# A change to a kernel

A Trainium2 kernel in raw Bass. Each change is traced through the code before it is run; then its result is given, and at the end why.

## The inputs

From the reference program:

~~~python
D_MODEL = 1024
BATCH = 1
SEQ = 512
DEPTH = 2
RG_WIDTH = D_MODEL // 2
RG_BLOCKS = 8
RG_BLOCK = RG_WIDTH // RG_BLOCKS
CONV_WIDTH = 4
RG_C = 8.0
GLA_HEADS = 4
GLA_VDIM = D_MODEL // 2
GLA_KDIM = GLA_VDIM // 2
GLA_HK = GLA_KDIM // GLA_HEADS
GLA_HV = GLA_VDIM // GLA_HEADS
GLA_LOWRANK = 16
GLA_GATE_TAU = 16.0
GLA_CHUNK = 64
EVEN_IN = 2 * RG_WIDTH + 2 * GLA_KDIM + 2 * GLA_VDIM + GLA_LOWRANK
MIX_WIDTH = RG_WIDTH + GLA_VDIM
FOX_HEADS = 16
FOX_HD = D_MODEL // FOX_HEADS
FOX_BLOCK = 128
ODD_IN = 4 * D_MODEL + FOX_HEADS
D_FF = 4 * D_MODEL
N_EVEN = (DEPTH + 1) // 2
N_ODD = DEPTH // 2
ALPHA = (2 * DEPTH) ** 0.25
BETA = (8 * DEPTH) ** -0.25
LN_EPS = 1e-5
RMS_EPS = 1e-6
HEAD_DIM = 64
ATTN_SCALE = HEAD_DIM ** -0.5
ROPE_THETA = 10000.0
Q_BLOCK = 128
NEG_INF = -1e30
NORM_EPS = 1e-6
A_HEADS = D_MODEL // (4 * HEAD_DIM)
A_KV_HEADS = max(1, A_HEADS // 2)
A_WINDOW = 128
B_HEADS = D_MODEL // (4 * HEAD_DIM)
B_KV_HEADS = 1
CMP_STRIDE = 16
SLC_LEN = 64
def setup_inputs(seed=0):
    out = dict(first_inputs(seed))
    for name, value in second_inputs(seed + 1).items():
        if name != "x":
            out[name + "_2"] = value
    return out
def setup_inputs(seed=0):
    import zlib
    import numpy as np
    out = dict(_drawn_inputs(seed))
    spreads = {}
    factors = {'ev_conv_b': 3.51,
     'ev_rg_ba': 54.325,
     'ev_rg_bx': 37.568,
     'ev_gla_w_up': 3.088,
     'ev_gla_b_up': 8.0,
     'ev_gla_norm_g': 6.621,
     'od_b_f': 37.488,
     'od_q_norm_g': 8.0,
     'od_k_norm_g': 8.0,
     'mlp_b1': 3.945,
     'mlp_b2': 2.772,
     'ada_b_2': 3.769,
     'attn_sinks_2': 8.0,
     'cmp_k_w1_2': 4.316,
     'cmp_k_w2_2': 4.387,
     'cmp_pe_k_2': 8.0,
     'cmp_pe_v_2': 8.0,
     'gdn_norm_2': 2.7}
    for name, (base, spread) in spreads.items():
        noise = np.random.default_rng([zlib.crc32(name.encode()), seed]).standard_normal(out[name].shape)
        drawn = base * np.exp(spread * noise) if base else spread * noise
        out[name] = jnp.asarray(drawn.astype(out[name].dtype))
    for name, factor in factors.items():
        out[name] = (out[name] * factor).astype(out[name].dtype)
    return out
~~~

## The kernel

This version passes the check below. Parts that the changes do not touch are left out, as marked.

~~~python
import collections
import numpy as np
import concourse.bass as bass
from concourse import mybir
from concourse.alu_op_type import AluOpType as ALU
P = 128
D = 1024
T = 512
KT = D // P
NTB = T // P
RING = 4
NSPLIT = 3
# ... lines 13 to 23 left out
FOX_H = 16
L2 = 2
FF2 = 2816
FF2_T = FF2 // P
HALF = 16
# ... lines 29 to 35 left out
        self.at, self.n = {}, 0
# ... lines 37 to 39 left out
CONST = Columns([("ident", 128), ("ones", 128), ("mean", 128), ("mean4", 128), ("one64", 128), ("mean64", 128), ("tri", 128),
# ... lines 41 to 123 left out
        for n, key in enumerate(keys):
# ... lines 125 to 133 left out
        for half in range(2):
# ... lines 135 to 150 left out
    for half in range(2):
# ... lines 152 to 181 left out
    for key in panel_keys():
# ... lines 183 to 185 left out
def compression_weights(i):
    first = np.stack([[panels_of(np.asarray(i[name][l])) for name in ("cmp_k_w1_2", "cmp_v_w1_2")] for l in range(L2)])
# ... lines 188 to 208 left out
def panel_keys():
    def with_ada(panels, a, b):
        out, n = [], len(panels)
        for i, key in enumerate(panels):
# ... lines 213 to 217 left out
        for half in range(2):
# ... lines 219 to 221 left out
    def ffn(l):
# ... lines 223 to 234 left out
    keys = []
# ... lines 236 to 248 left out
class Ledger:
    def __init__(self, nc, table):
        self.nc, self.table, self.made, self.sems, self.value = nc, table, {}, {}, {}
# ... lines 252 to 256 left out
    def step(self, name, by=1):
        sem = self.sem(name)
        self.value[name] += by
        return sem, by
    def mark(self, name, *event, by=1):
        sem = self.sem(name)
        self.value[name] += by
        self.also(name, *event)
        return sem, by
    def also(self, name, *event):
        assert event not in self.made, event
        self.made[event] = (name, self.value[name])
    def last(self, name):
        return self.sem(name), self.value[name]
    def at(self, *event):
        if not self.table:
            return self.sem("unknown"), 1
        name, value = self.table[event]
        return self.sem(name), value
def build(nc, io, table):
    ev = Ledger(nc, table)
    at, mark, step, last = ev.at, ev.mark, ev.step, ev.last
    v, s, g, pe, sp = nc.vector, nc.scalar, nc.gpsimd, nc.tensor, nc.sync
    B = [nc.alloc_psum_tensor(f"bank{k}", [P, 512], F32) for k in range(8)]
    KEYS = panel_keys()
    PANELS = {}
    for n, key in enumerate(KEYS):
        PANELS.setdefault(key, []).append(n)
    def sb(name, shape, dt=F32):
        return nc.alloc_sbuf_tensor(name, shape, dt)
    def sb_alias(name, base_after, shape, dt):
        return nc.alloc_sbuf_tensor_at(name, shape, dt, offset=base_after - 4 * int(np.prod(shape[1:])))
    X = sb("residual", [P, KT, T])
    U = sb("work", [P, KT, T])
    UHI = sb_alias("in_high", nc.sbuf_base, [P, KT, T], F32R)
# ... lines 292 to 297 stand in the diff
    WHI = sb("weights_high", [P, NSPLIT, KT * P], F32R)
    W2HI = sb_alias("work_3", nc.sbuf_base, [P, NSPLIT, KT * P], F32)
    WLO = sb("weights_low", [P, NSPLIT, KT * P], F32R)
    W2LO = sb_alias("work_4", nc.sbuf_base, [P, NSPLIT, KT * P], F32)
    C = sb("constants", [P, CONST.n])
    V1 = sb("vectors1", [P, VEC1.n])
    V2 = sb("vectors2", [P, L2 * VEC2.n])
    MODS = sb("modulations", [P, N_ADA])
    GAINS = sb("gains_of_layer", [P, L2 * 16])
    SC = sb("silu_c", [P, D])
    COL = sb("columns", [P, 256])
    PB = sb("probs", [P, 3, T])
    PT = sb("probs_T", [P, 2, T])
    TMP = sb("tmp", [P, 2, T + 3])
    def const(name, rows=P):
        c, w = CONST.at[name]
        return C[0:rows, c:c + w]
# ... lines 315 to 321 left out
    ident, ones = const("ident"), const("ones")
    EPS = {1e-5: const("eps")[:, 0:1], 1e-6: const("eps")[:, 1:2]}
    R = TMP[:, 0, 0:T]
# ... lines 325 to 333 left out
    half = lambda z: slice(64 * z, 64 * z + 64)
    wide = lambda a, n=4: H[:, a:a + n, :].rearrange("p a t -> p (a t)")
    u = lambda k: U[:, k, :]
    mix = lambda k: M[:, k, :]
    u_split = lambda k: (UHI[:, k, :], ULO[:, k, :])
    h_split = lambda k: (HSPLIT[:, 0, k, :], HSPLIT[:, 1, k, :])
    STAGE = 16
    landed = [nc.alloc_semaphore(f"panel_landed_{k}") for k in range(RING)]
# ... lines 342 to 346 left out
    def ahead(key):
        turn = split_turn[PANELS[key][-1]]
        i = turn + NSPLIT - 1
        for l in range(L2):
            if turn < hyb_turn(l):
                i = min(i, hyb_turn(l))
        return split_panels[min(i, len(split_panels) - 1)] + 1
# ... lines 354 to 395 left out
    hid = PT[:, 1, 0:4 * 32].rearrange("p (w m n) -> p w m n", w=2, m=2)
    kcmp, vcmp = H[:, CMP, 0:N_CMP], H[0:N_CMP, CMP, 64:128]
    hyb_mod = lambda l, n: MODS[:, 96 + 48 * l + 8 * n:104 + 48 * l + 8 * n]
    mix_gain = lambda l: GAINS[:, 16 * l:16 * l + 8]
    ffn_gain = lambda l: GAINS[:, 16 * l + 8:16 * l + 16]
    UT, KDEC = 4, 8
    PMB, ATL, XM, XTM, PM, KBG, VBT, EG = range(8)
    CMPM = M[:, 0:4, :].rearrange("p (n h) t -> p n (h t)", h=2)
# ... lines 404 to 409 stand in the diff
    gb_ = lambda h: (B[1], B[7])[h % 2]
    def split_tile(l, ahead_, h):
# ... lines 412 to 438 left out
    def hyb_items(l):
        items = []
        add, mul, c0 = const("cmp_add"), const("cmp_mul"), CONST.at["band"][0]
# ... lines 442 to 487 left out
    LATE = (0, 1, 2, 4, 5, 6, 7, 3)
    cols_half = lambda g: slice(256 * g, 256 * g + 256)
# ... lines 490 to 495 stand in the diff
        return PB[:, ROPES.index((key[0], *key[2:])) % 3, :]
    def hidden_ready(event, n, k, a=0):
        return (*event, a + n - 2) if k == 0 else (*event, a + n - 1) if k == n - 1 else None
    def tensor_program():
        turns = []
        def take(n):
            pe.wait_ge(landed[n % RING], 16 * (n // RING + 1))
            return ring[:, n % RING, :].rearrange("p (k c) -> p k c", k=KT)
        def gemm_bank(key):
            turns.append(key)
            bank_of[key] = B[len(turns) % 2]
            if len(turns) > 2:
                pe.wait_ge(*at("evicted", turns[-3]))
# ... lines 509 to 525 left out
        def gemm(key, x, ktiles=KT, ready=None, idle=0):
            bank = gemm_bank(key)
            busy(bank, idle)
            k = 0
            for n in PANELS[key]:
                z = split_turn[n] % NSPLIT
                pe.wait_ge(*at("low", n))
                for j in range(min(KT, ktiles - k)):
                    if ready is not None and ready(k) is not None:
                        pe.wait_ge(*at(*ready(k)))
                    cols = slice(j * P, j * P + P)
                    high, low = x(k)
                    pe.matmul(bank[:, :], WHI[:, z, cols], high, start=(k == 0), stop=False)
                    pe.matmul(bank[:, :], WHI[:, z, cols], low, start=False, stop=False)
                    ins = pe.matmul(bank[:, :], WLO[:, z, cols], high, start=False, stop=(k == ktiles - 1))
                    k += 1
                ins.then_inc(*mark("panels_used", "used", n))
            ev.also("panels_used", "gemm", key)
        def gemm_some(key, a, b, ready=None):
# ... lines 545 to 561 left out
        def gemm_pair(keys, x, ready, between=lambda k: None, idle=5):
            banks, used = [gemm_bank(keys[0])], [PANELS[key][0] for key in keys]
            busy(banks[0], idle)
            banks.append(gemm_bank(keys[1]))
            for n in used:
                pe.wait_ge(*at("low", n))
            for k in range(KT + 2):
                between(k)
                for bank, n, j in zip(banks, used, (k, k - 2)):
                    if not 0 <= j < KT:
                        continue
                    if j == k:
                        pe.wait_ge(*at(*ready(k)))
                    z, cols = split_turn[n] % NSPLIT, slice(j * P, j * P + P)
                    high, low = x(j)
                    pe.matmul(bank[:, :], WHI[:, z, cols], high, start=(j == 0), stop=False)
                    pe.matmul(bank[:, :], WHI[:, z, cols], low, start=False, stop=False)
                    ins = pe.matmul(bank[:, :], WLO[:, z, cols], high, start=False, stop=(j == KT - 1))
                    if j == KT - 1:
                        ins.then_inc(*mark("panels_used", "used", n))
                        ev.also("panels_used", "gemm", keys[used.index(n)])
        def gemm_tok(name, panels, per, width, event, banks, between=lambda i: None):
# ... lines 584 to 597 left out
        def gemm_eight():
# ... lines 599 to 612 left out
                ins.then_inc(*mark("panels_used", "used", n))
            for key in (("q", 0), ("q", 1), ("k", 0), ("k", 1)):
                ev.also("panels_used", "gemm", key)
# ... lines 616 to 625 stand in the diff
        def ln_shift(i):
            pe.wait_ge(*at("ln_sum4", i))
            ins = pe.matmul(B[2][:, :], const("mean4"), LN_SUM, start=True, stop=True)
# ... lines 629 to 644 left out
        def project(key, i, ready, first=0, x=u_split):
# ... lines 646 to 654 left out
        def mlp(l, i):
            for half in range(2):
                if half == 0:
                    gemm_pair([("up", l, 0, 0), ("up", l, 0, 1)], u_split, lambda k: ("norm_out", "ln", i - 1, k),
                              idle=10 if i == 3 else 5)
# ... lines 660 to 665 left out
        def even():
# ... lines 667 to 698 left out
            for h in range(4):
                hp, ho = h // 2, 64 * (h % 2)
                for c in range(8):
                    o, col = 64 * (c % 2), (c // 2) * P + hp * 64
# ... lines 703 to 705 left out
            for c in range(8):
                o, b = 64 * (c % 2), c // 2
                for h in range(4):
                    hp, ho = h // 2, 64 * (h % 2)
                    col = kv_col(c, hp)
# ... lines 711 to 790 left out
        def fox():
# ... lines 792 to 824 left out
            def out_free(d):
                if d % 4 == 0:
                    if d == 0:
                        pe.wait_ge(*at("fv_out", 1, NTB - 1))
                    if d >= 8:
# ... lines 830 to 836 stand in the diff
                    n = 16 * (m // GH) + GH * b + m % GH
                    for y in range(2):
                        ins = pe.matmul(B[6][half(y), n:n + 1], PB[:, m % 3, chunk(2 * b + y)], ones[:, 0:1],
                                        start=True, stop=True)
                ins.then_inc(*mark("tensor_hybrid", "l2_sum", l, m))
            def compress(which, m):
# ... lines 843 to 849 left out
                        ins = pe.matmul(B[2 + m][half(y), 0:N_CMP], CMPW[:, kk // KT, kk % KT, half(y)], x[:, kk, :],
                                        start=(kk == 0), stop=(kk == 15))
# ... lines 852 to 860 stand in the diff
            z(0)
            pe.wait_ge(*at("gcol", l))
            pe.wait_ge(*at("tok_out", l, NTB - 1))
            pe.matmul(B[7][:, 0:16], const("tri"), gcol, start=True, stop=True)
            pe.matmul(B[7][:, 16:32], const("one64"), gcol, start=True, stop=True)
            for h in range(GH):
                for b in range(NTB):
                    n = 32 + 8 * h + 2 * b
                    for y in range(2):
                        ins = pe.matmul(B[7][half(y), n:n + 2], c4(gcol)[:, b, h:h + 1].broadcast_to([P, 64]),
# ... lines 871 to 907 left out
            for h in range(2):
                pe.wait_ge(*at("gdn_rms", l, h))
# ... lines 910 to 930 stand in the diff
                    pe.wait_ge(*at("cmp_done", l))
            def fill(d, part):
                if (d, part) in STEPS:
                    delta_step(l, *STEPS[d, part])
                if part == "behind the product" and STEPS.get((d, 0), ("",))[0] == "scan":
                    delta_step(l, "decayed", STEPS[d, 0][1])
                for h in NORM_HEADS.get((d, part), ()):
                    pe.wait_ge(*at("gdn_square", l, 1))
                    ins = pe.matmul(norm_bank(h)[:, :], ones, U[:, 4 + h, :], start=True, stop=True)
# ... lines 940 to 1095 left out
    def vector_program():
# ... lines 1097 to 1109 left out
        def prepare(upto):
            nonlocal prepared
            while prepared < upto:
                n = prepared
                prepared += 1
                if KEYS[n][0] == "ada":
                    modulation(n, KEYS[n][1])
                elif n in split_turn:
                    low(n)
        def softplus_neg(sem, out, x, tmp, event):
# ... lines 1120 to 1122 left out
            v.tensor_tensor(out, tmp, out, ALU.subtract).then_inc(*mark(sem, "softplus_neg", event))
            v.wait_ge(*last(sem))
        def conv4(sem, src, tile, wcol, bias, event):
            v.tensor_scalar(tile, src[:, 0:T], wcol(0), bias, ALU.mult,
                            ALU.add if bias is not None else ALU.bypass).then_inc(*step(sem))
            for j in range(1, 4):
# ... lines 1129 to 1144 stand in the diff
            v.scalar_tensor_tensor(X[:, m, :], X[:, m, :], ALPHA, TMP[:, m % 2, 0:T], ALU.mult,
                                   ALU.add).then_inc(*mark("residual", *event))
        def gated(key, m, gcol_, event):
            prepare(ahead(key))
            v.wait_ge(*at("gemm", key))
            v.scalar_tensor_tensor(X[:, m, :], B_of(key)[:, :], gcol_[:, m:m + 1], X[:, m, :], ALU.mult,
                                   ALU.add).then_inc(*mark("residual", "evicted", key))
            ev.also("residual", *event)
        def ln_sum4(i, m):
            if 1 <= m <= 3:
                v.wait_ge(*at("res", i, m))
                v.tensor_tensor(LN_SUM, X[:, 0, :] if m == 1 else LN_SUM, X[:, m, :], ALU.add).then_inc(
# ... lines 1157 to 1186 left out
        def layer_norm(i, gcol_, bcol, mod):
# ... lines 1188 to 1193 left out
                    v.tensor_tensor(LN_VAR, B[3][:, :], LN_REST, ALU.subtract).then_inc(*mark("vector_norm", "ln_v", i))
# ... lines 1195 to 1197 left out
            if mod is not None:
                v.wait_ge(*last("modulations"))
                v.tensor_tensor(LNG, gcol_, mod[:, 8:16], ALU.mult).then_inc(*step("modulations"))
                v.tensor_tensor(LNS, bcol, mod[:, 8:16], ALU.mult).then_inc(*step("modulations"))
                v.wait_ge(*last("modulations"))
                v.tensor_tensor(LNS, LNS, mod[:, 0:8], ALU.add).then_inc(*mark("modulations", "ln_shift", i))
                v.tensor_scalar(RB, bcol, ALPHA, None, ALU.mult).then_inc(*mark("modulations", "res_bias", i))
                v.wait_ge(*last("modulations"))
            v.wait_ge(*at("ln_r", i))
            v.wait_ge(*at("ln_centre", i, KT - 1))
            if mod is not None:
                norm_split(("ln", i), lambda k: LNG[:, k:k + 1], lambda k: LNS[:, k:k + 1], ln_root(i))
# ... lines 1210 to 1212 left out
            if i == 3:
                for k in range(KT):
                    v.wait_ge(*at("x_square", "in", 0, k))
                    v.tensor_scalar(X[:, k, :], X[:, k, :], bcol[:, k:k + 1], None, ALU.add).then_inc(
                        *mark("vector_norm", "ln_x", 3, k))
# ... lines 1218 to 1224 stand in the diff
                                       ALU.subtract).then_inc(*mark("vector_norm", "norm_out", *event, k))
            for k in range(KT):
                if ready is not None:
                    v.wait_ge(*at(*ready, k))
                v.scalar_tensor_tensor(H[:, STAGE + k, :], X[:, k, :], gain(k), root, ALU.mult, ALU.mult).then_inc(
# ... lines 1230 to 1235 stand in the diff
            norm_split(event, lambda k: gain[:, k:k + 1], lambda k: shift[:, k:k + 1], R,
                       ("ln_x", 3) if event == ("mix", 0) else None)
        def input_low(k, src, high, event):
            v.wait_ge(*at(*high))
            v.tensor_tensor(ULO[:, k, :], src, UHI[:, k, :].bitcast(F32), ALU.subtract).then_inc(
                *mark("vector_norm", *event))
        def hidden_low(at_, tmp, high, event):
            v.wait_ge(*at(*high))
            v.tensor_tensor(HSPLIT[:, 1, at_, :], tmp, HSPLIT[:, 0, at_, :].bitcast(F32), ALU.subtract).then_inc(
                *mark("vector_mlp", *event))
        def mlp(l, i, mod):
            for half in range(2):
                for j in range(HALF):
# ... lines 1249 to 1251 left out
                    v.wait_ge(*at("evicted", key))
                    v.tensor_tensor(h, h, h, ALU.mult).then_inc(*mark("vector_mlp", "up_square", l, half, j))
# ... lines 1254 to 1262 left out
                    v.tensor_tensor(gb, gb, RB, ALU.add).then_inc(*mark("modulations", "mlp_gate", l))
# ... lines 1264 to 1296 left out
        def even():
# ... lines 1298 to 1364 left out
            for c in range(7):
                v.wait_ge(*last(sem))
                for hp in range(2):
                    col = kv_col(c, hp)
# ... lines 1369 to 1462 left out
        def fox():
            sem = "vector_fox"
            z, tmp = TMP[0:FOX_H, 0, 0:T], TMP[0:FOX_H, 1, 0:T]
            prepare(ahead(("fl",)))
            softplus_neg(sem, H[0:FOX_H, 30, :], z, tmp, "fl")
            v.tensor_tensor_scan(NF, const("ones", FOX_H)[:, 0:1].broadcast_to([FOX_H, T]), H[0:FOX_H, 30, :], 0.0,
                                 ALU.mult, ALU.add).then_inc(*mark(sem, "forget"))
# ... lines 1470 to 1483 left out
            def bias(i):
# ... lines 1485 to 1501 left out
            def end(d):
# ... lines 1503 to 1508 left out
            paired_attention(("fox",), fox_items(), FOX_PROBS, [B[4], B[5]], FOX_SLOTS, bias, fill, end)
            for k in (KT - 2, KT - 1):
                input_low(k, M[:, k, :], ("fox_high", k), ("fox_low", k))
        def gains(l, n, name, dst):
            v.wait_ge(*at("vec2", l))
            v.wait_ge(*last("modulations"))
            v.tensor_tensor(dst, hyb_mod(l, n), vec2(l, name), ALU.mult).then_inc(*mark("modulations", "gains", l, n))
        def hybrid(l):
# ... lines 1517 to 1523 stand in the diff
                v.tensor_tensor(rope_rot(key), rope_rot(key), const("sin"), ALU.mult).then_inc(*step(sem))
                v.tensor_tensor(dst, rope_raw(key), const("cos"), ALU.mult).then_inc(*step(sem))
                v.wait_ge(*last(sem))
                v.tensor_tensor(dst, dst, rope_rot(key), ALU.add).then_inc(*mark(sem, "rope", key))
            def conv(m):
                prepare(ahead(("conv", l, m)))
                v.wait_ge(*at("evicted", ("conv", l, m)))
                conv4(sem, TMP[:, m % 2, :], H[:, m, :], lambda j: vec2(l, "conv_w", 12 * j + m, 12 * j + m + 1), None,
# ... lines 1532 to 1534 left out
            def windows(which, src, pos):
                x, base = H[:, XK + which, 0:16 * N_CMP], M[:, src, :]
                v.wait_ge(*at("evicted", (("kc", "vc")[which], l)))
                for jp in range(16):
                    v.tensor_scalar(x[:, jp * N_CMP:(jp + 1) * N_CMP], base[:, 2 * jp:2 * jp + 16 * (N_CMP - 1) + 1:16],
                                    vec2(l, pos, jp, jp + 1), None, ALU.add).then_inc(
# ... lines 1541 to 1592 left out
                v.wait_ge(*at("causal"))
            attention_and_delta(l)
            input_low(3, M[:, 3, :], ("hyb_high", l, 3), ("hyb_low", l, 3))
# ... lines 1596 to 1611 stand in the diff
                        *mark("vector_mlp", "evicted", ("gup", l, j)))
# ... lines 1613 to 1621 stand in the diff
                    delta_columns(l, part)
                if (d, part) in STEPS:
                    delta_step(l, *STEPS[d, part])
# ... lines 1625 to 1662 left out
        def delta_step(l, name, *which):
            sem = "vector_gdn"
            col = lambda a, h: c4(a)[:, :, h:h + 1].broadcast_to([P, NTB, P])
# ... lines 1666 to 1771 left out
        v.tensor_scalar(scales, scales, 1.0, None, ALU.add).then_inc(*step("modulations"))
        scales = V1[:, c0 + 96:c0 + 192].rearrange("p (s x) -> p s x", x=24)[:, :, 8:16]
        v.tensor_scalar(scales, scales, 1.0, None, ALU.add).then_inc(*step("modulations"))
# ... lines 1775 to 1799 left out
    def scalar_program():
# ... lines 1801 to 1807 left out
        def prepare(upto):
            nonlocal prepared
            while prepared < upto:
                n = prepared
                prepared += 1
                if n in split_turn:
                    high(n)
        def evict(key, dst, func=ACT.Copy, view=lambda z: z, **kw):
# ... lines 1816 to 1835 left out
        def inv_sqrt(sem, bank, eps, out, event, scale=1.0, key=None):
            s.activation(out, bank[:, :], ACT.Ln, bias=EPS[eps], scale=scale).then_inc(
                *(step(sem) if key is None else mark(sem, "evicted", key)))
            s.wait_ge(*last(sem))
            s.activation(out, out, ACT.Exp, scale=-0.5).then_inc(*mark(sem, *event))
        def residual(key, m, gcol_, bias, before):
# ... lines 1842 to 1845 left out
            tmp = TMP[:, m % 2, 0:T]
# ... lines 1847 to 1868 left out
        def layer_norm(i, bcol, mod):
            sem = "scalar_norm"
            if i == 0:
# ... lines 1872 to 1875 left out
                inv_sqrt(sem, B[3], 1e-5, ln_root(i), ("ln_r", i))
            else:
# ... lines 1878 to 1881 left out
                s.wait_ge(*at("ln_v", i))
                inv_sqrt(sem, LN_VAR, 1e-5, ln_root(i), ("ln_r", i))
# ... lines 1884 to 1887 left out
            for k in range(KT):
                s.wait_ge(*at("ln_norm", i, k))
                s.activation(H[:, 24 + k, :], X[:, k, :], ACT.Square, bias=bcol[:, k:k + 1]).then_inc(
                    *mark(sem, "x_square", "in", 0, k))
        def norm_high(event, shift):
            for k in range(KT):
# ... lines 1894 to 1902 stand in the diff
            s.activation(HSPLIT[:, 0, at_, :], tmp, ACT.Copy).then_inc(*mark("scalar_mlp", *event))
        def mlp(l, i, mod):
            for half in range(2):
                for j in range(HALF):
                    h = TMP[:, j % 2, 0:T]
                    if j > 1:
                        s.wait_ge(*at("up_low", l, half, j - 2))
                    b1 = 32 * l + HALF * half + j
                    evict(("up", l, half, j), h, ACT.Relu, bias=vec1("mlp_b1", b1, b1 + 1))
# ... lines 1912 to 1923 left out
        def even():
# ... lines 1925 to 1946 left out
            def gate(half):
                for m in range(4):
                    s.wait_ge(*at("rg_sum", half, m))
                    s.activation(H[:, (RT, IT)[half] + m, :], rg_bank(m)[:, :], ACT.Sigmoid,
                                 bias=vec1(("rg_ba", "rg_bx")[half], m, m + 1)).then_inc(*mark(sem, "rg_gate", half, m))
# ... lines 1952 to 1994 left out
            def root(h):
# ... lines 1996 to 2057 left out
        def fox():
            sem = "scalar_fox"
            z, tmp = TMP[0:FOX_H, 0, 0:T], TMP[0:FOX_H, 1, 0:T]
# ... lines 2061 to 2070 left out
            def root(hp, z):
# ... lines 2072 to 2077 left out
            def gate(hp):
# ... lines 2079 to 2114 left out
            for k in (KT - 2, KT - 1):
                input_high(k, M[:, k, :], ("fox_mix", k), ("fox_high", k))
        def hybrid(l):
# ... lines 2118 to 2128 stand in the diff
                    src = q ^ 1
                    ins = s.activation(rope_rot(key)[32 * q:32 * q + 32, :], B_of(key)[32 * src:32 * src + 32, :], ACT.Copy,
# ... lines 2131 to 2136 stand in the diff
                evict(("conv", l, m), TMP[:, m % 2, 3:3 + T])
            def conv_out(m):
                s.wait_ge(*at("conv", l, m))
                s.activation(H[:, m, :], H[:, m, :], ACT.Silu).then_inc(*mark(sem, "conv_done", l, m))
# ... lines 2141 to 2147 left out
            def swap(src, low_, high_, event):
                s.wait_ge(*at("rope", (event, l)))
                s.activation(H[64:P, low_, :], M[0:64, src, :], ACT.Copy).then_inc(*step(sem))
                s.activation(H[0:64, high_, :], M[64:P, src, :], ACT.Copy).then_inc(*step(sem))
                s.activation(H[0:64, low_, :], M[0:64, src, :], ACT.Copy).then_inc(*step(sem))
                s.activation(H[64:P, high_, :], M[64:P, src, :], ACT.Copy).then_inc(*mark(sem, "swapped", l, event))
# ... lines 2154 to 2219 left out
            s.activation(H[0:64, CMP, 0:N_CMP], B[2][0:64, 0:N_CMP], ACT.Copy).then_inc(*step(sem))
            s.activation(H[64:P, CMP, 0:N_CMP], B[4][64:P, 0:N_CMP], ACT.Copy).then_inc(*step(sem))
            s.activation(vcmp, B[3][0:N_CMP, 0:64], ACT.Copy).then_inc(*mark(sem, "cmp_done", l))
# ... lines 2223 to 2226 left out
            s.activation(lnq, B[6][:, 0:16], ACT.Ln, bias=const("eps")[:, 2:3], scale=float(P)).then_inc(*step(sem))
            s.activation(lnk, B[6][:, 16:32], ACT.Ln, bias=EPS[1e-6]).then_inc(*mark(sem, "l2_ln", l))
            attention_and_delta(l)
            input_high(3, M[:, 3, :], ("hyb_mix", l, 3), ("hyb_high", l, 3))
            prepare(split_panels[hyb_turn(l) + 1] + 1)
            def squares(event, key, m):
# ... lines 2233 to 2247 stand in the diff
                    prepare(ahead(("gup", l, j)))
                    s.wait_ge(*at("evicted", ("gup", l, j)))
                    hidden_high(j - a, tmp, ("gup_high", l, j))
                if a + HALF >= FF2_T:
                    exp_ln_tables()
# ... lines 2253 to 2258 stand in the diff
                if (d, part) == (0, 0):
                    s.wait_ge(*at("gdn_exponents", l))
                    s.activation(glast, B[7][:, 32:64], ACT.Exp).then_inc(*step("scalar_gdn"))
                    s.activation(brow, COL[:, 64:80], ACT.Exp, scale=0.5).then_inc(*step("scalar_gdn"))
# ... lines 2263 to 2266 left out
                for h in NORM_HEADS.get((d, part), ()):
# ... lines 2268 to 2271 left out
            def end(d):
                if d in HYB_ENDS:
                    t = HYB_ENDS[d]
                    s.wait_ge(*at("hyb", l, "product", d))
# ... lines 2276 to 2377 left out
    def gpsimd_program():
# ... lines 2379 to 2381 left out
        for hd in range(FOX_H):
            if hd >= 4:
                g.wait_ge(*at("fox", "max", 8 * ((hd - 4) // 2) + 6 + hd % 2))
            g.dma_start(fox_bias(hd), io["forget"][hd:hd + 1, :].broadcast_to([P, T])).then_inc(
                *mark(f"bias_landed_{hd % 4}", "bias_landed", hd, by=16))
    def sync_program():
# ... lines 2388 to 2394 stand in the diff
                sp.dma_start(PT[:, 0, 0:2 * P], io["cmp2"][l]).then_inc(*mark("cmp2_landed", "cmp2_landed", l, by=16))
            if n >= RING:
                before = KEYS[n - RING]
                if before[0] == "ada":
                    sp.wait_ge(*at("ada", before[1]))
                else:
                    sp.wait_ge(*at("low", n - RING))
            sp.dma_start(ring[:, n % RING, :], io["stream"][n]).then_inc(landed[n % RING], 16)
# ... lines 2403 to 2408 left out
def kernel(**inputs):
# ... lines 2410 to 2412 left out
    first, second = compression_weights(i)
# ... lines 2414 to 2436 left out
~~~

## The check

Each version is built for the chip and then run in the instruction-level simulator with its race detector on. The run must end, and the outputs must be finite and agree with the reference within bounds. A version can fail by a data race, a semaphore race, a deadlock, NaN or inf, wrong values, a read of memory that it has not written, or a refusal by the build. The simulator fills memory that was never written with NaN and refuses most reads of bytes that still belong to an earlier tile.

## Change 1, to the kernel above

~~~diff
--- before.py
+++ after.py
@@ -292,6 +292,7 @@
     ULO = sb("in_low", [P, KT, T], F32R)
     U2 = sb_alias("work_2", nc.sbuf_base, [P, KT, T], F32)
     M = sb("mixer_out", [P, KT, T])
+    RAWLO = sb_alias("raw_low", nc.sbuf_base, [P, KT, T], F32R)
     H = sb("hidden", [P, 32, T])
     HSPLIT = sb_alias("hidden_split", nc.sbuf_base, [P, 2, HALF, T], F32R)
     ring = sb("weight_ring", [P, RING, KT * P])
@@ -404,6 +405,16 @@
     CMPW = CMPM.rearrange("p n (k c) -> p n k c", k=KT)
     CMPW2 = PT[:, 0, 0:2 * P].rearrange("p (m c) -> p m c", m=2)
     glast = COL[:, 32:64]
+    RAW = 6
+    raw_hi = lambda k: HSPLIT[:, 0, RAW + k, :]
+    raw_split = lambda k: (raw_hi(k), RAWLO[:, k, :])
+    raw_prod = H[:, RAW + KT:RAW + KT + 2, :].rearrange("p a t -> p (a t)").rearrange("p (k c) -> p k c", k=KT)
+    raw_part = lambda i: TMP[:, 1, i * P:i * P + P]
+    raw_shift = lambda i: COL[:, 120 + i:121 + i]
+    RAW_R = PT[:, 1, :]
+    raw_pair = lambda event: [("gate", event[1], 0), ("gup", event[1], 0)] if event[0] == "ffn" else ropes_of(event[1])[0:2]
+    is_raw = lambda event: event[0] == "ffn" or event == ("mix", 1)
+    before_raw = lambda event: ("hyb", event[1]) if event[0] == "ffn" else ("ffn", event[1] - 1)
     ulo = lambda n: U2[:, n, :]
     gw = lambda e, n: ulo(n) if e == 0 else U[:, n, :]
     ga = lambda h: (B[0], B[6])[h % 2]
@@ -490,6 +501,8 @@
     bank_of = {}
     B_of = lambda key: bank_of[key]
     ROPES = [("aq", 0), ("aq", 1), ("ak",), ("bq", 0), ("bq", 1), ("ks",)]
+    def ropes_of(l):
+        return [(r[0], l, *r[1:]) for r in ROPES]
     def rope_raw(key):
         return H[:, BQ + key[2], :] if key[0] == "bq" else TMP[:, {("aq", 0): 0, ("ak",): 0}.get((key[0], *key[2:]), 1), 0:T]
     def rope_rot(key):
@@ -616,10 +629,27 @@
         def mean_of_sums(bank, event, total, tiles, ready):
             pe.wait_ge(*at("partial", *event))
             pe.matmul(bank[:, :], const("mean"), total, start=True, stop=False, skip_group_check=True)
-            for z in range(2):
-                pe.wait_ge(*at(*ready(KT - 2 + z)))
-                ins = pe.matmul(bank[:, :], const("mean"), tiles[z], start=False, stop=z == 1, skip_group_check=True)
+            mean_of_rest(bank, event, tiles, ready)
+        def mean_of_rest(bank, event, tiles, ready):
+            n = len(tiles)
+            for z in range(n):
+                pe.wait_ge(*at(*ready(KT - n + z)))
+                ins = pe.matmul(bank[:, :], const("mean"), tiles[z], start=False, stop=z == n - 1, skip_group_check=True)
             ins.then_inc(*mark("tensor_means", *event, KT - 1))
+        def raw_gemm(event):
+            sums = before_raw(event)
+            def between(k):
+                if k == 1:
+                    pe.wait_ge(*at("partial", "ms", *sums))
+                    pe.matmul(B[3][:, :], const("mean"), H[:, 24, :], start=True, stop=False, skip_group_check=True)
+                elif k == 2:
+                    for i in range(2):
+                        pe.wait_ge(*at("raw_part", *event, i))
+                        ins = pe.matmul(B[2][:, i:i + 1], raw_part(i), ones[:, 0:1], start=True, stop=True)
+                    ins.then_inc(*mark("tensor_means", "raw_sum", *event))
+                elif k == 3:
+                    mean_of_rest(B[3], ("ms", *sums), (H[:, 31, :],), lambda j: ("x_square", *sums, j))
+            gemm_pair(raw_pair(event), raw_split, lambda k: ("raw_low", *event, k), between, idle=0)
         def mean_step(bank, src, k, event):
             ins = pe.matmul(bank[:, :], const("mean"), src, start=(k == 0), stop=(k == KT - 1), skip_group_check=True)
             ins.then_inc(*mark("tensor_means", *event, k))
@@ -830,7 +860,7 @@
                         pe.wait_ge(*at("fox_mix", d // 4 - 2))
             paired_attention(("fox",), fox_items(), FOX_PROBS, [B[4], B[5]], FOX_SLOTS, begin, fill, out_free)
         def hybrid(l):
-            ropes = [("aq", l, 0), ("aq", l, 1), ("ak", l), ("bq", l, 0), ("bq", l, 1), ("ks", l)]
+            ropes = ropes_of(l)
             def l2_sum(m):
                 pe.wait_ge(*at("l2_square", l, m))
                 for b in range(NTB):
@@ -852,9 +882,13 @@
                 ins.then_inc(*mark("tensor_hybrid", "cmp", l, which, m))
             conv = lambda m: gemm(("conv", l, m), u_split)
             z = lambda m: gemm(("z", l, m), u_split)
-            gemm_pair(ropes[0:2], u_split, lambda k: ("norm_out", "mix", l, k))
+            if is_raw(("mix", l)):
+                raw_gemm(("mix", l))
+            else:
+                gemm_pair(ropes[0:2], u_split, lambda k: ("norm_out", "mix", l, k))
             for key in (*ropes[2:5], ("kc", l), ("vc", l), ropes[5]):
-                gemm(key, u_split)
+                first = key == ropes[2] and is_raw(("mix", l))
+                gemm(key, u_split, ready=(lambda k: ("norm_out", "mix", l, k)) if first else None)
             gemm_tok(("tok", l), 3, 3, N_TOK, ("tok", l), B[4:8])
             conv(0)
             conv(1)
@@ -910,21 +944,20 @@
             gemm_late(("hyb_out", l, 0), LATE, lambda k: ("hyb_low", l, k))
             for m in range(1, KT):
                 gemm(("hyb_out", l, m), u_split)
-            mean_square(("hyb", l))
+            raw_gemm(("ffn", l))
             for a in range(0, FF2_T, HALF):
                 tiles = min(HALF, FF2_T - a)
                 for j in range(a, a + tiles):
-                    if j == 0:
-                        gemm_pair([("gate", l, 0), ("gup", l, 0)], u_split, lambda k: ("norm_out", "ffn", l, k))
-                    else:
-                        gemm(("gate", l, j), u_split)
+                    if j:
+                        gemm(("gate", l, j), u_split, ready=(lambda k: ("norm_out", "ffn", l, k)) if j == 1 else None)
                         gemm(("gup", l, j), u_split)
                 for m in range(KT):
                     gemm(("fdown", l, a, m), h_split, tiles,
                                ready=lambda k: hidden_ready(("gup_low", l), tiles, k, a) if m == 0 else None)
-            mean_square(("ffn", l))
+            if l == L2 - 1:
+                mean_square(("ffn", l))
         def mean_square(event):
-            mean_of_sums(B[3], ("ms", *event), H[:, 24, :], (H[:, 30, :], H[:, 31, :]), lambda k: ("x_square", *event, k))
+            mean_of_sums(B[3], ("ms", *event), H[:, 24, :], (H[:, 31, :],), lambda k: ("x_square", *event, k))
         def attention_and_delta(l):
             def begin(d):
                 if d == 0:
@@ -1129,16 +1162,16 @@
                 v.wait_ge(*last(sem))
                 ins = v.scalar_tensor_tensor(tile, src[:, j:j + T], wcol(j), tile, ALU.mult, ALU.add)
                 ins.then_inc(*(step(sem) if j < 3 else mark(sem, *event)))
-        def partial_sum(sem, total, tiles, m, event):
-            if 1 <= m <= KT - 3:
+        def partial_sum(sem, total, tiles, m, event, end=KT - 3):
+            if 1 <= m <= end:
                 if ev.value.get(sem):
                     v.wait_ge(*last(sem))
                 v.tensor_tensor(total, tiles(0) if m == 1 else total, tiles(m), ALU.add).then_inc(
-                    *(mark(sem, "partial", *event) if m == KT - 3 else step(sem)))
+                    *(mark(sem, "partial", *event) if m == end else step(sem)))
         def square_sum(event, m):
-            if 1 <= m <= KT - 3:
+            if 1 <= m <= KT - 2:
                 v.wait_ge(*at("x_square", *event, m))
-            partial_sum("vector_sums", H[:, 24, :], lambda k: H[:, 24 + k, :], m, ("ms", *event))
+            partial_sum("vector_sums", H[:, 24, :], lambda k: H[:, 24 + k, :], m, ("ms", *event), KT - 2)
         def residual(key, i, m, event):
             prepare(ahead(key))
             v.wait_ge(*at("evicted", key))
@@ -1218,7 +1251,41 @@
         def ln_scale(i, k, gcol_):
             v.scalar_tensor_tensor(X[:, k, :], X[:, k, :], gcol_[:, k:k + 1], ln_root(i), ALU.mult, ALU.mult).then_inc(
                 *mark("vector_norm", "ln_norm", i, k))
-        def norm_split(event, gain, shift, root, ready=None):
+        def raw_low(event, m, gain):
+            v.wait_ge(*at("raw_high", *event, m))
+            v.scalar_tensor_tensor(RAWLO[:, m, :], X[:, m, :], gain[:, m:m + 1], raw_hi(m).bitcast(F32), ALU.mult,
+                                   ALU.subtract).then_inc(*mark("vector_norm", "raw_low", *event, m))
+        def raw_bias(event, i, shift):
+            sem, (n,) = "vector_raw", PANELS[raw_pair(event)[i]]
+            v.wait_ge(landed[n % RING], 16 * (n // RING + 1))
+            w = ring[:, n % RING, :].rearrange("p (k c) -> p k c", k=KT)
+            col = shift.rearrange("p (k c) -> p k c", c=1).broadcast_to([P, KT, P])
+            if ev.value.get(sem):
+                v.wait_ge(*last(sem))
+            v.tensor_tensor(raw_prod, w, col, ALU.mult).then_inc(*step(sem))
+            for half in (4, 2):
+                v.wait_ge(*last(sem))
+                v.tensor_tensor(raw_prod[:, 0:half, :], raw_prod[:, 0:half, :], raw_prod[:, half:2 * half, :],
+                                ALU.add).then_inc(*step(sem))
+            v.wait_ge(*last(sem))
+            v.tensor_tensor(raw_part(i), raw_prod[:, 0, :], raw_prod[:, 1, :], ALU.add).then_inc(
+                *mark(sem, "raw_part", *event, i))
+        def raw_tiles(event, m, gain, shift):
+            raw_low(event, m, gain)
+            if m in (4, 6):
+                raw_bias(event, (m - 4) // 2, shift)
+        def raw_norm(event, gain, shift, outs):
+            keys = raw_pair(event)
+            prepare(ahead(keys[0]))
+            v.wait_ge(*at("rms_r", *event))
+            def evict_raw(i):
+                v.wait_ge(*at("gemm", keys[i]))
+                v.tensor_tensor(outs[i], B_of(keys[i])[:, :], RAW_R, ALU.mult).then_inc(
+                    *mark("vector_raw", "evicted", keys[i]))
+            norm_split(event, lambda k: gain[:, k:k + 1], lambda k: shift[:, k:k + 1], RAW_R,
+                       between=lambda k: evict_raw(0) if k == 5 else None)
+            evict_raw(1)
+        def norm_split(event, gain, shift, root, ready=None, between=lambda k: None):
             def tile_low(k):
                 v.wait_ge(*at("norm_high", *event, k))
                 v.scalar_tensor_tensor(ULO[:, k, :], H[:, STAGE + k, :], shift(k), UHI[:, k, :].bitcast(F32), ALU.add,
@@ -1230,6 +1297,7 @@
                     *mark("vector_norm", "norm_scaled", *event, k))
                 if k:
                     tile_low(k - 1)
+                between(k)
             tile_low(KT - 1)
         def rms_norm(event, gain, shift):
             v.wait_ge(*at("rms_r", *event))
@@ -1517,7 +1585,10 @@
             sem = "vector_hybrid"
             v.wait_ge(*at("vec2", l))
             v.wait_ge(*last("modulations"))
-            rms_norm(("mix", l), mix_gain(l), hyb_mod(l, 0))
+            if is_raw(("mix", l)):
+                raw_norm(("mix", l), mix_gain(l), hyb_mod(l, 0), [rope_rot(key) for key in ropes_of(l)[0:2]])
+            else:
+                rms_norm(("mix", l), mix_gain(l), hyb_mod(l, 0))
             def rope(key, dst):
                 prepare(ahead(key))
                 v.wait_ge(*at("rope_in", key))
@@ -1596,16 +1667,26 @@
             prepare(split_panels[hyb_turn(l) + 1] + 1)
             gate = hyb_mod(l, 2)
             for m in range(KT):
+                if m == KT - 1:
+                    square_sum(("hyb", l), m - 1)
                 gated(("hyb_out", l, m), m, gate, ("x_new", "hyb", l, m))
-                square_sum(("hyb", l), m - 1)
-            v.wait_ge(*last("modulations"))
-            rms_norm(("ffn", l), ffn_gain(l), hyb_mod(l, 3))
+                if m < KT - 1:
+                    square_sum(("hyb", l), m - 1)
+                raw_tiles(("ffn", l), m, ffn_gain(l), hyb_mod(l, 3))
+            raw_norm(("ffn", l), ffn_gain(l), hyb_mod(l, 3), [TMP[:, 0, 0:T], TMP[:, 1, 0:T]])
             gate = hyb_mod(l, 5)
             for a in range(0, FF2_T, HALF):
                 tiles = min(HALF, FF2_T - a)
                 for j in range(a, a + tiles):
                     tmp = TMP[:, j % 2, 0:T]
                     prepare(ahead(("gup", l, j)))
+                    if j == 0:
+                        v.wait_ge(*at("raw_silu", l))
+                        v.wait_ge(*last("vector_raw"))
+                        v.scalar_tensor_tensor(tmp, TMP[:, 1, 0:T], raw_shift(1), tmp, ALU.add, ALU.mult).then_inc(
+                            *mark("vector_mlp", "raw_gated", l))
+                        hidden_low(j - a, tmp, ("gup_high", l, j), ("gup_low", l, j))
+                        continue
                     v.wait_ge(*at("evicted", ("gate", l, j)))
                     v.wait_ge(*at("gemm", ("gup", l, j)))
                     v.tensor_tensor(tmp, B_of(("gup", l, j))[:, :], tmp, ALU.mult).then_inc(
@@ -1613,9 +1694,14 @@
                     hidden_low(j - a, tmp, ("gup_high", l, j), ("gup_low", l, j))
                 for m in range(KT):
                     v.wait_ge(*last("residual"))
+                    if a + HALF >= FF2_T and m == KT - 1:
+                        square_sum(("ffn", l), m - 1)
                     gated(("fdown", l, a, m), m, gate, ("x_new", "ffn", l, a, m))
                     if a + HALF >= FF2_T:
-                        square_sum(("ffn", l), m - 1)
+                        if m < KT - 1:
+                            square_sum(("ffn", l), m - 1)
+                        if l + 1 < L2:
+                            raw_tiles(("mix", l + 1), m, mix_gain(l + 1), hyb_mod(l + 1, 0))
         def attention_and_delta(l):
             def fill(d, part):
                 if d == 0:
@@ -1894,9 +1980,17 @@
                 s.wait_ge(*at("norm_scaled", *event, k))
                 s.activation(UHI[:, k, :], H[:, STAGE + k, :], ACT.Identity, bias=shift[:, k:k + 1]).then_inc(
                     *mark("scalar_norm", "norm_high", *event, k))
-        def rms_norm(event, before, shift):
+        def raw_high(event, m, gain):
+            s.activation(raw_hi(m), X[:, m, :], ACT.Copy, scale=gain[:, m:m + 1]).then_inc(
+                *mark("scalar_norm", "raw_high", *event, m))
+        def raw_norm(event, shift, scale):
+            prepare(ahead(raw_pair(event)[0]))
+            s.wait_ge(*at("raw_sum", *event))
+            s.activation(COL[:, 120:122], B[2][:, 0:2], ACT.Copy, scale=scale).then_inc(*mark("scalar_norm", "raw_bias", *event))
+            rms_norm(event, before_raw(event), shift, RAW_R)
+        def rms_norm(event, before, shift, root=R):
             s.wait_ge(*at("ms", *before, KT - 1))
-            inv_sqrt("scalar_norm", B[3], 1e-6, R, ("rms_r", *event))
+            inv_sqrt("scalar_norm", B[3], 1e-6, root, ("rms_r", *event))
             if shift is not None:
                 norm_high(event, shift)
         def hidden_high(at_, tmp, event):
@@ -2118,11 +2212,17 @@
             sem = "scalar_hybrid"
             s.wait_ge(*at("vec2", l))
             s.wait_ge(*at("gains", l, 1))
-            rms_norm(("mix", l), ("in", 0) if l == 0 else ("ffn", l - 1), hyb_mod(l, 0))
+            if is_raw(("mix", l)):
+                raw_norm(("mix", l), hyb_mod(l, 0), 0.125)
+            else:
+                rms_norm(("mix", l), ("in", 0), hyb_mod(l, 0))
             def rope(key, scale, before):
                 if before is not None:
                     s.wait_ge(*at("rope", before))
                 prepare(ahead(key))
+                if is_raw(("mix", l)) and key in ropes_of(l)[0:2]:
+                    rope_of_raw(key, scale)
+                    return
                 s.wait_ge(*at("gemm", key))
                 s.activation(rope_raw(key), B_of(key)[:, :], ACT.Copy, scale=scale).then_inc(*step("scalar_evict"))
                 for q in range(4):
@@ -2131,6 +2231,16 @@
                                        scale=scale if q % 2 else -scale)
                     ins.then_inc(*(mark("scalar_evict", "evicted", key) if q == 3 else step("scalar_evict")))
                 ev.also("scalar_evict", "rope_in", key)
+            def rope_of_raw(key, scale):
+                s.wait_ge(*at("evicted", key))
+                s.activation(rope_raw(key), rope_rot(key), ACT.Identity, scale=scale, bias=raw_shift(key[2])).then_inc(
+                    *step("scalar_raw"))
+                s.wait_ge(*last("scalar_raw"))
+                for q in range(4):
+                    src = q ^ 1
+                    ins = s.activation(rope_rot(key)[32 * q:32 * q + 32, :], rope_raw(key)[32 * src:32 * src + 32, :], ACT.Copy,
+                                       scale=1.0 if q % 2 else -1.0)
+                    ins.then_inc(*(mark("scalar_raw", "rope_in", key) if q == 3 else step("scalar_raw")))
             def conv_in(m, before):
                 prepare(ahead(("conv", l, m)))
                 s.wait_ge(*(at("conv_edge", l) if before is None else at("conv", l, before)))
@@ -2233,15 +2343,24 @@
                 s.wait_ge(*at("x_new", *key))
                 s.activation(H[:, 24 + m, :], X[:, m, :], ACT.Square).then_inc(
                     *mark("scalar_hybrid", "x_square", *event, m))
+            s.wait_ge(*at("gains", l, 4))
             for m in range(KT):
                 prepare(ahead(("hyb_out", l, m)))
+                s.wait_ge(*at("x_new", "hyb", l, m))
+                raw_high(("ffn", l), m, ffn_gain(l))
                 squares(("hyb", l), ("hyb", l, m), m)
-            s.wait_ge(*at("gains", l, 4))
-            rms_norm(("ffn", l), ("hyb", l), hyb_mod(l, 3))
+            raw_norm(("ffn", l), hyb_mod(l, 3), 1.0)
             for a in range(0, FF2_T, HALF):
                 tiles = min(HALF, FF2_T - a)
                 for j in range(a, a + tiles):
                     tmp = TMP[:, j % 2, 0:T]
+                    if j == 0:
+                        s.wait_ge(*at("evicted", ("gate", l, 0)))
+                        s.activation(tmp, tmp, ACT.Silu, bias=raw_shift(0)).then_inc(*mark("scalar_raw", "raw_silu", l))
+                        prepare(ahead(("gup", l, j)))
+                        s.wait_ge(*at("raw_gated", l))
+                        hidden_high(j - a, tmp, ("gup_high", l, j))
+                        continue
                     if j - a > 1:
                         s.wait_ge(*at("gup_low", l, j - 2))
                     evict(("gate", l, j), tmp, ACT.Silu)
@@ -2253,6 +2372,9 @@
                 for m in range(KT):
                     prepare(ahead(("fdown", l, a, m)))
                     if a + HALF >= FF2_T:
+                        if l + 1 < L2:
+                            s.wait_ge(*at("x_new", "ffn", l, a, m))
+                            raw_high(("mix", l + 1), m, mix_gain(l + 1))
                         squares(("ffn", l), ("ffn", l, a, m), m)
         def attention_and_delta(l):
             def fill(d, part):
@@ -2388,7 +2510,7 @@
         for n, key in enumerate(KEYS):
             if key[0] == "kc":
                 l = key[1]
-                sp.wait_ge(*(at("hyb_low", l - 1, 7) if l else at("ln_v", 3)))
+                sp.wait_ge(*(at("gemm", ("aq", l, 1)) if l else at("ln_v", 3)))
                 sp.dma_start(CMPM, io["cmp"][l, 0, 0:2].rearrange("n p c -> p n c")).then_inc(
                     *mark("cmp_first_landed", "cmp_landed", l, 0, 0, by=16))
                 sp.wait_ge(*(at("hyb", l - 1, "product", 31) if l else at("fox", "product", 31)))
~~~

### Trace

1. Hunks in order.
- Names: RAWLO aliases M; raw_hi is HSPLIT[:,0,6..13] (H[6..13]); raw_prod is H[14..15]; raw_part is TMP[:,1,0:256]; raw_shift is COL[:,120:122]; RAW_R is PT[:,1].
- ropes_of(l) helper.
- PE: mean_of_rest; raw_gemm, with B[3] for the mean, B[2] columns 0:2 for the shift product, and the pair banks.
- PE hybrid: raw_gemm for ("mix",1) and ("ffn",l); the norm_out wait moves to the next gemm; mean_square takes one tail tile.
- Vector: partial_sum end, raw_low, raw_bias, raw_norm, norm_split's between, and the j == 0 FFN branch.
- Scalar: raw_high, raw_norm, rope_of_raw, and the j == 0 branch.
- Sync: the compression DMA for l=1 waits on gemm ("aq",1,1).

2. Algebra. The norm gives r·g·x + shift, and W applied to it is r·W(gx) + W·shift. raw_prod is w[p,k,c]·shift[p,k]. The folds are 0:4+4:8, 0:2+2:4, then 0+1, covering all eight k. The matmul `raw_part(i), ones[:, 0:1]` sums over p and leaves c on partitions, matching the gemm output rows. raw_prod holds 2·512 = 1024 = 8·128 elements. The query bias is multiplied by 0.125, and rope_of_raw computes scale·z + bias. With ATTN_SCALE = 64^-0.5 = 0.125 the two agree. The rotated half takes its sign from ±1.0, since scale is already inside. RAWLO = x·g − hi, so high plus low restores gx. Values close.

3. Sum of squares. Does every tile enter once? square_sum(m-1) runs at m = 1..7, so tiles 1..6 are added to tile 0 and "partial" is marked with tile 6. `mean_of_rest(..., (H[:, 31, :],), ...)` has n=1, waits x_square 7, and carries stop=True. All eight are counted, and ("ms",...,7) is marked. At m=7 square_sum(6) runs before gated(7) and needs x_square 6, which scalar issues after x_new 6. No cycle. The call for ("in",0) is in omitted lines and cannot be judged.

4. Ring read by raw_bias. Can the panel be replaced before the read? For gate 0, raw_bias runs at m=4. gated(4) prepares through hyb_out 6, two turns ahead, so low(gate 0) has not run. At m=6 gated prepares through gate 0, not gup 0, so the gup panel is also intact. Sync reloads a slot only after `at("low", n - RING)`. Has it landed? Without ada panels between, gate is hyb_out 0 + 8 and needs low(hyb_out 4), done at m=2; gup needs low(hyb_out 5), done at m=3. The same counts hold for fdown followed by aq0 and aq1, since six k-tiles fit one panel. The ada interleaving is in omitted lines. The wait uses 16*(n//RING+1), the full count for that slot, with one DMA in flight per slot.

5. H overlap. In the last fdown pass a=16, tiles=6: PE reads HSPLIT[:,0,0..5] = H[0..5] and HSPLIT[:,1,0..5] = H[16..21]. raw_hi is H[6..13], raw_prod H[14..15], and squares H[24..31]. All disjoint. Pass a=0 read H[6..15], but x_new of the last pass follows those gemms on PE, whose matmuls complete in order by the Trainium skill's TensorE page. In the FFN, hidden tile 6 overwrites raw_hi(0) only after the raw pair has completed. STAGE writes H[16..23] come after rms_r, which needs x_square 7 and hence fdown 7.

6. M overlap. For ("ffn",l), RAWLO[0] is written after gemm hyb_out 0, which needed all hyb_low, hence all reads of M by the splits. For ("mix",1), would the next compression DMA overwrite RAWLO[0..3]? The new wait `at("gemm", ("aq", l, 1))` stands behind both raw gemms. Does it block the stream? Printed PE order is aq0, aq1, ak, bq0, bq1, kc, so the aq panels are not behind kc if KEYS follows that order. Rope destinations in M are written after evict_raw(1), which waits for gemm aq1.

7. PE and bank cycle. gemm_pair takes both banks first: it waits for the evictions of hyb_out 6 and 7. gated(7) provides the latter without needing raw_gemm. Then k=1 waits partial, k=2 raw_part, k=3 x_square 7; each producer precedes any wait on the pair. The next gemm waits evicted gate 0, from evict_raw(0) at k=5. At that point vector waits only for gemm gate 0, already ahead of it on PE. That gemm's norm_out waits are then met. `prepare(ahead(keys[0]))` covers the third panel, so `low` for gate 1 or ak exists. No cycle.

8. PSUM. The two B[2] matmuls are complete one-shot groups in separate columns, and the open mean group is in B[3], another bank. Scalar reads B[2] after raw_sum and B[3] after ms. Vector reads the pair's bank 0 after its gemm, while PE works in the other.

9. TMP and COL. evict_raw(1) overwrites raw_part; can PE still be reading it? gemm of the second key follows both column matmuls on PE. At j=0 scalar waits raw_gated before going to j=1, where evict overwrites TMP[:,1]; raw_gated was its reader. Vector waits last("vector_raw") for its own write and raw_silu for tmp. raw_shift is written before inv_sqrt, whose own `s.wait_ge(*last(sem))` on scalar_norm covers it; vector gets it through raw_silu. Columns 120:122 might be used elsewhere in omitted lines; no printed use meets them.

10. Gains. ("ffn",l) gained `s.wait_ge(*at("gains", l, 4))` ahead of raw_high, and vector's raw_low is ordered behind it, replacing the removed modulations wait. For ("mix",1) scalar reads mix_gain(1) behind only x_new of fdown. If gains(1,1) is issued earlier on vector, x_new comes from a later instruction of that strict FIFO engine, after intervening waits. The place of gains(1,1) and of the layer 1 ada panels is omitted. This is the largest open item, since hyb_mod(1,0) must also be ready by m=4.

11. RAW_R in PT[:,1]: attention of the layer is over, cmp2 lands in PT[:,0], and hid is used only after the compression gemms. raw_prod chains carry waits between dependent vector instructions. rope_of_raw waits last("scalar_raw") before the swap from rope_raw into rope_rot. Scale and bias operands are [P,1] per partition, which the Trainium skill's ScalarE page allows. Aliases add no space.

12. Weighing. No printed line gives a fault. The riskiest new access is the RAWLO alias under the compression DMA, closed by the new wait on gemm ("aq", l, 1). Next is the ring read, closed by the low(n) turn count. The unseen placement of layer 1's gains and ada panels leaves some risk of a race. The forecast is a pass.

Verdict before the run: it passes the check (chance of passing: 77 in 100).

### Result

The version passed the check.

## Why change 1 passed

A near version failed with a data race:

~~~text
RaceCondition: Single-core race (core 0)
READ(raw_low_51) without proper synchronization with prior op WRITE(mixer_out) that updates cmp_first_landed to 32, but this READ only waited on cmp_first_landed >= 16. The prior op is SDMA packets on HWDGE queue of SP (qSPDynamicHW) engines 0,1,2,3,4,5,6,7,8,9,10,11,12,13,14,15 (#500 on engine 0).
Prior Instruction I-26152 :  SP DMACopy wait:S[vector_norm]>=186 out=[dt.float32@mixer_out_set:[[4096, 128], [1024, 2], [1, 1024]]] in=[dt.float32@cmp_set+1048576:[[1024, 128], [131072, 2], [1, 1024]]] queue=qSPDynamicHW mode=Copy oob_is_err=True cce_op=AluOpType.bypass single_packet=False ant_dge_precooked=True  update:S[cmp_first_landed]+=16
[cut]
~~~

From that version to this one:

~~~diff
--- before.py
+++ after.py
@@ -2511,5 +2511,5 @@
             if key[0] == "kc":
                 l = key[1]
-                sp.wait_ge(*(at("hyb_low", l - 1, 7) if l else at("ln_v", 3)))
+                sp.wait_ge(*(at("gemm", ("aq", l, 1)) if l else at("ln_v", 3)))
                 sp.dma_start(CMPM, io["cmp"][l, 0, 0:2].rearrange("n p c -> p n c")).then_inc(
                     *mark("cmp_first_landed", "cmp_landed", l, 0, 0, by=16))
~~~

The easiest place to break was the new alias: `RAWLO` occupies the bytes of `M`, and `CMPM = M[:,0:4,:]` is filled by DMA. For l=1, `raw_low` writes `RAWLO[:, m, :]` during the last `fdown` pass and `raw_gemm(("mix", 1))` reads it.

The line that keeps this right is `sp.wait_ge(*(at("gemm", ("aq", l, 1)) if l else at("ln_v", 3)))`. `("aq", 1, 1)` is the second key of the raw pair, so its last matmul follows every read of `RAWLO`. The first key's gemm ends earlier in the same in-order matmul stream.

The near version waited on `at("hyb_low", l - 1, 7)`, a `vector_norm` mark made before `hyb_out` of layer 0. The message shows that DMA with `S[vector_norm]>=186`. It writes two runs of 1024 floats per partition, which is `M` tiles 0 to 3, and raises `cmp_first_landed` to 32. The read of `raw_low` had behind it only the value 16, from layer 0's load. Nothing ordered the layer 1 load after the reads, so it could overwrite `RAWLO` tiles 0 to 3. The reader is likely a matmul of the raw pair.

The rule is from the code (the alias) and the message: a DMA that reuses a buffer last read by a compute engine must wait for that reader.

The trace in hindsight. The forecast was right. Step 6 decided it: it asked whether the next compression DMA would overwrite `RAWLO[0..3]` and closed that with the new wait, the very line that separates the two versions. Recounted: folds over 8 k-tiles, passes of 16 and 6 tiles, and the two-turn lead in step 4 all hold. Steps 3, 4, 9 and 10 left doubts on left-out lines: the `("in", 0)` sum, the ada panels, other users of columns 120:122, and the place of `gains(1,1)`. The pass settles these for the simulator's check only; the chip was not run.

To carry over. When a change puts a new tensor on the bytes of a buffer that a DMA refills, check that the refill waits for the last reader of the new tensor, not only of the old one, and that this reader does not itself stand behind the refill.
